# A change to a kernel

A Trainium2 kernel in raw Bass. Each change is traced through the code before it is run; then its result is given, and at the end why.

## The inputs

From the reference program:

~~~python
D_MODEL = 1024
BATCH = 1
SEQ = 1024
DEPTH = 2
DEC_BATCH = 1
DEC_SEQ = 512
PAST_LEN = 128
GRID_W = 64
NA_HEADS = 8
NA_HEAD_DIM = 64
NA_WIN_ROWS = 8
NA_WIN_COLS = 16
NA_W = NA_HEADS * NA_HEAD_DIM
CONV_CH = 512
CONV_WIDTH = 31
MLA_HEADS = 8
MLA_NOPE = 64
MLA_ROPE = 32
MLA_V = 64
Q_LORA = 256
KV_LORA = 128
ROPE_THETA = 10000.0
ATTN_BLOCK = 128
MLA_W = MLA_HEADS * MLA_V
FNET_GROUPS = 4
FNET_GROUP_DIM = 128
FNET_W = FNET_GROUPS * FNET_GROUP_DIM
PLE_DIM = 256
EPS = 1e-6
N_EVEN = (DEPTH + 1) // 2
N_ODD = DEPTH // 2
EVEN_SPLITS = (NA_W, NA_W, NA_W, NA_W, CONV_CH, CONV_CH, CONV_CH)
ODD_SPLITS = (Q_LORA, KV_LORA, MLA_ROPE, MLA_W, FNET_W, FNET_W)
EVEN_IN = sum(EVEN_SPLITS)
ODD_IN = sum(ODD_SPLITS)
kernel_name = "hybrid_natten_conformer_mla_fnet_encoder"
_drawn_inputs = setup_inputs
def setup_inputs(seed: int = 0) -> dict:
    key = jax.random.key(seed)
    ks = jax.random.split(key, 24)
    f32 = jnp.float32
    def nrm(k, shape, fan_in):
        return jax.random.normal(k, shape, f32) * (fan_in ** -0.5)
    def gain(k, shape):
        return 1.0 + 0.02 * jax.random.normal(k, shape, f32)
    return {
        "x_prompt": jax.random.normal(ks[0], (BATCH, SEQ, D_MODEL), f32),
        "x_sample": jax.random.normal(ks[1], (DEC_BATCH, DEC_SEQ, D_MODEL), f32),
        "p_prompt": jax.random.normal(ks[2], (DEPTH, BATCH, SEQ, PLE_DIM), f32),
        "p_sample": jax.random.normal(ks[3], (DEPTH, DEC_BATCH, DEC_SEQ, PLE_DIM), f32),
        "g_pre": gain(ks[4], (DEPTH, D_MODEL)),
        "g_post": gain(ks[5], (DEPTH, D_MODEL)),
        "w_ple": nrm(ks[6], (DEPTH, PLE_DIM, D_MODEL), PLE_DIM),
        "w_ple_gate": nrm(ks[7], (DEPTH, D_MODEL, D_MODEL), D_MODEL),
        "w_in_e": nrm(ks[8], (N_EVEN, D_MODEL, EVEN_IN), D_MODEL),
        "rpb": 0.1 * jax.random.normal(ks[9], (N_EVEN, NA_HEADS, 2 * NA_WIN_ROWS - 1, 2 * NA_WIN_COLS - 1), f32),
        "dw_w": nrm(ks[10], (N_EVEN, CONV_WIDTH, CONV_CH), CONV_WIDTH),
        "dw_b": 0.02 * jax.random.normal(ks[11], (N_EVEN, CONV_CH), f32),
        "cln_g": gain(ks[12], (N_EVEN, CONV_CH)),
        "cln_b": 0.02 * jax.random.normal(ks[13], (N_EVEN, CONV_CH), f32),
        "w_out_e": nrm(ks[14], (N_EVEN, NA_W + CONV_CH, D_MODEL), NA_W + CONV_CH),
        "w_in_o": nrm(ks[15], (N_ODD, D_MODEL, ODD_IN), D_MODEL),
        "q_norm_g": gain(ks[16], (N_ODD, Q_LORA)),
        "kv_norm_g": gain(ks[17], (N_ODD, KV_LORA)),
        "w_uq": nrm(ks[18], (N_ODD, Q_LORA, MLA_HEADS * (MLA_NOPE + MLA_ROPE)), Q_LORA),
        "w_ukv": nrm(ks[19], (N_ODD, KV_LORA, MLA_HEADS * (MLA_NOPE + MLA_V)), KV_LORA),
        "w_out_o": nrm(ks[20], (N_ODD, MLA_W + FNET_W, D_MODEL), MLA_W + FNET_W),
    }
def setup_inputs(seed=0):
    import zlib
    import numpy as np
    out = dict(_drawn_inputs(seed))
    spreads = {}
    factors = {'g_post': 2.951,
     'rpb': 3.265,
     'cln_g': 3.467,
     'cln_b': 3.714,
     'q_norm_g': 8.0,
     'kv_norm_g': 8.0}
    for name, (base, spread) in spreads.items():
        noise = np.random.default_rng([zlib.crc32(name.encode()), seed]).standard_normal(out[name].shape)
        drawn = base * np.exp(spread * noise) if base else spread * noise
        out[name] = __import__('jax').numpy.asarray(drawn.astype(out[name].dtype))
    for name, factor in factors.items():
        out[name] = (out[name] * factor).astype(out[name].dtype)
    return out
~~~

## The kernel

This version passes the check below. Parts that the changes do not touch are left out, as marked.

~~~python
from contextlib import ExitStack
import concourse.bass as bass
from concourse import mybir
import numpy as np
F32 = mybir.dt.float32
F32R = mybir.dt.float32r
ALU = mybir.AluOpType
ACT = mybir.ActivationFunctionType
AX = mybir.AxisListType
P = 128
D = 1024
SEQS = (1024, 512)
TOK = sum(SEQS)
NT = TOK // P
NB = TOK // 512
KC = D // P
# ... lines 17 to 21 left out
GRID = 64
TAPS = 31
PAD = TAPS // 2
EPS = 1e-6
BIG = 1e30
PAIRCOLS = KC * HALF
QCOLS = PAIRCOLS // 4
PAIRS = ["u0", "q", "v", "u1", "k", "ga", "gb",
         "out0_a", "out0_b", "gate0_a", "gate0_b",
         "lat", "gc", "f", "gd",
         "up", "dft",
         "out1_a", "out1_b", "gate1_a", "gate1_b"]
PIDX = {n: i for i, n in enumerate(PAIRS)}
QBASE = [4 * i for i in range(len(PAIRS) + 1)]
THREE = ((0, 0), (0, 1), (1, 0))
class Ctx:
    def __init__(self, nc, stack):
# ... lines 39 to 50 stand in the diff
        return s
    def renew_semaphores(self):
        self.nc.clear_and_free_semaphores(self.sems)
        self.nc.all_engine_barrier()
        self.sems = []
    def dram(self):
        d = lambda name, *shape: self.nc.dram_tensor(name, list(shape), F32).ap()
        self.q = d("q_parts", 2, HALF, TOK)
        self.k = d("k_parts", 2, HALF, TOK)
        self.v = d("v_by_window", GRID, 4, TOK // (4 * GRID), HALF)
        self.gate_a = d("gate_a", TOK, HALF)
        self.gate_b = d("gate_b", TOK, HALF)
        self.conv = d("conv_fm", 4, P, TOK)
        self.attn = [d(f"attn{l}", TOK, HALF) for l in range(2)]
        self.o = d("o_half", TOK, HALF)
        self.x1 = d("x1", TOK, D)
        self.x2 = d("x2", TOK, D)
# ... lines 68 to 75 left out
        self.dmix = d("fnet_out", 4, P, TOK)
# ... lines 77 to 86 left out
def split_quarter(g, pool, n):
# ... lines 88 to 90 left out
    lo = g.W[1][:, pair % 2, off:off + QCOLS]
# ... lines 92 to 95 left out
    pool.tensor_tensor(lo, raw, hi.bitcast(F32), ALU.subtract).then_inc(g.w_ready, 1)
# ... lines 97 to 99 left out
def wait_pair(g, pe, name):
    pe.wait_ge(g.w_ready, QBASE[PIDX[name] + 1])
# ... lines 102 to 104 left out
def w_at(g, name, part, lo, n):
    return g.W[part][:, PIDX[name] % 2, lo:lo + n]
def rms_scale(pool, g, ss, n, done, base):
    w = ss.shape[-1]
    pool.tensor_scalar(ss, ss, 1.0 / n, EPS, ALU.mult, ALU.add).then_inc(done, 1)
    pool.wait_ge(done, base + 1)
    pool.tensor_tensor(ss, ss, g.mhalf[:, 0:1].broadcast_to([P, w]), ALU.pow).then_inc(done, 1)
def prologue(g):
    nc = g.nc
    with ExitStack() as st:
# ... lines 115 to 133 left out
        @g.cur.gpsimd
# ... lines 135 to 141 left out
        @g.cur.scalar
# ... lines 143 to 158 left out
        @g.cur.vector
# ... lines 160 to 174 left out
        @g.cur.tensor
# ... lines 176 to 188 left out
def project(g, pe, name, fm, order, psum, unit0, free, done, banks=8):
    for j in range(12):
# ... lines 191 to 204 left out
        mm.then_inc(done, 1)
FM_ORDER = [(c, b) for c in range(4) for b in range(NB)]
U_ORDER = [(2 * cc + s, b) for cc in range(2) for b in range(NB) for s in range(2)]
def in_even(g):
    nc = g.nc
    names = ["u0", "q", "v", "u1", "k", "ga", "gb"]
    with ExitStack() as st:
# ... lines 212 to 221 left out
        stored = [g.sem(f"ie_stored{i}") for i in range(4)]
# ... lines 223 to 255 left out
        def hi_out(s, u):
            return sum(32 if kinds[v] == "v" else 16 for v in range(u) if hi_slot[v] is not None and hi_slot[v] % 4 == s)
# ... lines 258 to 287 left out
        def _(sp):
# ... lines 289 to 291 left out
            for u, kd in enumerate(kinds):
# ... lines 293 to 296 left out
                if kd in ("copy", "gate"):
                    sp.wait_ge(ev_dve, by_dve[u + 1])
                    sp.dma_start(dest(u, 1), stage[:, slot[u] % 4]).then_inc(stored[slot[u] % 4], 16)
# ... lines 300 to 308 left out
            for i in range(4):
                sp.wait_ge(stored[i], 16 * (sum(x in ("copy", "gate") for x in kinds) // 4))
# ... lines 311 to 313 left out
        @g.cur.gpsimd
# ... lines 315 to 321 left out
        @g.cur.scalar
# ... lines 323 to 342 left out
        @g.cur.vector
        def _(dve):
# ... lines 345 to 358 left out
            def gate_unit(u):
# ... lines 360 to 362 left out
                if s >= 4:
                    dve.wait_ge(stored[s % 4], 16 * (s // 4))
# ... lines 365 to 382 left out
            def lo_unit(u):
                sl, n = slot[u] % 4, names[u // 12]
                dve.wait_ge(ev_act, by_act[u + 1])
                if slot[u] >= 4:
                    dve.wait_ge(stored[sl], 16 * (slot[u] // 4))
# ... lines 388 to 399 left out
        @g.cur.tensor
# ... lines 401 to 405 left out
class Pipeline:
    CREDITS = {"scored": 0, "minned": 2, "exped": 0, "turned": 3, "hi": 0, "lo": 2, "weighed": NG + 1,
# ... lines 408 to 455 left out
def natten(g):
    nc = g.nc
    with ExitStack() as st:
# ... lines 459 to 468 left out
        S = sb("s", [P, 3, 384])
# ... lines 470 to 484 left out
        hi, lo, weighed, copied, back, inverted, normed = [sem(n) for n in ("hi", "lo", "weighed", "copied", "back", "inverted", "normed")]
# ... lines 486 to 543 left out
        @g.cur.gpsimd
# ... lines 545 to 569 left out
        @g.cur.tensor
        def _(pe):
# ... lines 572 to 583 left out
            def turn(j):
                u, a = j // 2, j % 2
                pe.wait_ge(exped, j + 1)
                if a == 0 and u >= 2:
                    pe.wait_ge(lo, u - 1)
# ... lines 589 to 591 left out
            def weigh(u):
                h, i = u // NA_U, u % NA_U
                v = lambda cw, rb: V[:, h % 2, 6 * cw + rb]
                pe.wait_ge(lo, u + 1)
# ... lines 596 to 634 left out
        @g.cur.scalar
# ... lines 636 to 660 left out
        @g.cur.vector
        def _(dve):
# ... lines 663 to 681 left out
            def low(u):
# ... lines 683 to 685 left out
                dve.tensor_tensor(at(1), ps_t[:, u % 2, :, 0:n], at(0).bitcast(F32), ALU.subtract).then_inc(lo, 1)
# ... lines 687 to 712 left out
def out_proj(g, l):
# ... lines 714 to 717 left out
    with ExitStack() as st:
# ... lines 719 to 724 left out
        gpost = sb("gpost", [P, D])
        ost = sb("ost", [P, 2, HALF])
        orl = sb("orl", [P, 2, HALF])
        bn = sb("bn", [P, 2, 6])
        mv = sb("mv", [P, 2, 2])
        ss = sb("ss", [P, 2, NT])
        ps_o = st.enter_context(nc.psum_tensor(pre + "ps_o", [P, 2, HALF], F32))
        ps_t = st.enter_context(nc.psum_tensor(pre + "ps_t", [P, 2, D], F32))
        ps_n = st.enter_context(nc.psum_tensor(pre + "ps_n", [P, 2, HALF], F32))
        sem = lambda n: g.sem(pre + n)
        rows_in, cln_in, gpost_in = [sem("rows_in0"), sem("rows_in1")], sem("cln_in"), sem("gpost_in")
        conv_in = [sem("conv_in0"), sem("conv_in1")]
        conv_t, stats, yrow, tanhed, urow = sem("conv_t"), sem("stats"), sem("yrow"), sem("tanhed"), sem("urow")
        cln_ready, mixed = sem("cln_ready"), sem("mixed")
        turned, hi, lo, mm_done = sem("turned"), sem("hi"), sem("lo"), sem("mm")
        staged, squared = sem("staged"), sem("squared")
        pooled = sem("pooled")
# ... lines 742 to 747 stand in the diff
        fm_rows = lambda s: inb[:, s, 2].rearrange("p (c t) -> p c t", c=4)
        @g.block(pre + "phase").sync
        def _(sp):
            def load_conv(t):
                if t >= 2:
                    sp.wait_ge(conv_t, t - 1)
                sp.dma_start(fm_rows(t % 2), g.conv[:, :, t * P:(t + 1) * P].rearrange("c p t -> p c t")).then_inc(conv_in[t % 2], 16)
            if l == 0:
                load_conv(0)
                for i in range(2):
                    sp.dma_start(cln[:, i], g.cln[i:i + 1, :].broadcast_to([P, HALF])).then_inc(cln_in, 16)
            def load(t):
                s = t % 2
                if t >= 2:
                    sp.wait_ge(mixed, (2 if l == 0 else 1) * (t - 1))
                    if l == 1:
                        sp.wait_ge(lo, 2 * (t - 1))
# ... lines 765 to 772 left out
            for i in range(NT + lag):
# ... lines 774 to 782 left out
                if t >= 0:
                    sp.wait_ge(staged, t + 1)
                    sp.dma_start(tiles_of(g.o, t), ost[:, t % 2]).then_inc(stored[t % 2], 16)
# ... lines 786 to 788 left out
            def load_x(t):
                s = t % 2
                if t < 2:
                    sp.wait_ge(mixed, (2 if l == 0 else 1) * NT)
                    if l == 1:
                        sp.wait_ge(lo, 2 * NT)
                    sp.wait_ge(stored[s], 16 * NT // 2)
# ... lines 796 to 801 left out
            for t in range(NT):
                sp.wait_ge(x1_rows, 3 * (t + 1))
                sp.dma_start(tiles_of(g.x1, t), inb[:, t % 2, 2:4].rearrange("p a c -> p (a c)")).then_inc(x1_stored[t % 2], 16)
# ... lines 805 to 808 left out
            for i in range(2):
                sp.wait_ge(x1_stored[i], 16 * NT // 2)
        @g.cur.gpsimd
        def _(pool):
            def mix_a(t):
# ... lines 814 to 817 left out
                pool.tensor_tensor(mix[:, s, 0:HALF], inb[:, s, 0], inb[:, s, 1], ALU.mult).then_inc(mixed, 1)
            second = list(quarters(f"out{l}_b"))
            for step in range(-4, NT):
# ... lines 821 to 825 left out
                if 0 <= t < NT:
                    mix_a(t)
                    if l == 0:
                        pool.wait_ge(urow, t + 1)
                        pool.tensor_tensor(mix[:, t % 2, HALF:D], yb[:, t % 2], inb[:, t % 2, 3], ALU.mult).then_inc(mixed, 1)
# ... lines 831 to 841 left out
        @g.cur.scalar
        def _(act):
# ... lines 844 to 856 left out
            for step in range(-4, NT):
# ... lines 858 to 865 left out
                if step >= 0:
                    t = step
                    act.wait_ge(mm_done, t + 1)
                    if t >= 2:
                        act.wait_ge(stored[t % 2], 16 * (t // 2))
# ... lines 871 to 879 left out
        @g.cur.vector
        def _(dve):
            def split_lo(t, n):
# ... lines 883 to 888 left out
                dve.tensor_tensor(at(1, 0, k), ps_t[:, s, 0:k * P].rearrange("p (k c) -> p k c", c=P), at(0, 0, k).bitcast(F32),
                                  ALU.subtract).then_inc(lo, 1)
                if k == 4:
                    dve.wait_ge(hi, base + 2)
                    dve.tensor_tensor(at(1, 4, 8), inb[:, s, 2].rearrange("p (k c) -> p k c", c=P), at(0, 4, 8).bitcast(F32),
                                      ALU.subtract).then_inc(lo, 1)
            for step in range(-4, NT):
# ... lines 896 to 911 left out
                if l == 0 and 0 <= t < NT:
                    y = yb[:, t % 2]
                    dve.wait_ge(pooled, 2 * (t + 1))
                    if t >= 2:
                        dve.wait_ge(mixed, 2 * (t - 1))
# ... lines 917 to 924 left out
            for step in range(NT + 2):
                if step < NT:
# ... lines 927 to 931 left out
                    if t >= 2:
                        dve.wait_ge(x1_stored[s], 16 * (t // 2))
# ... lines 934 to 940 left out
        @g.cur.tensor
        def _(pe):
            def product(t, c):
                name = f"out{l}_" + "ab"[c]
                n = c * NT + t
                if c == 0:
                    pe.wait_ge(lo, (1 if l == 0 else 2) * (t + 1))
# ... lines 948 to 960 left out
            for step in range(-4, NT):
# ... lines 962 to 970 left out
                if 0 <= t < NT:
                    pe.wait_ge(mixed, (2 if l == 0 else 1) * (t + 1))
                    if t >= 2:
                        pe.wait_ge(lo, (1 if l == 0 else 2) * (t - 2) + 1)
# ... lines 975 to 977 left out
            for step in range(NT + 2):
                if step < NT:
                    product(step, 1)
                if step >= 2:
# ... lines 982 to 984 left out
                    pe.wait_ge(lo, base if t < 2 else base + t - 1)
                    rows_turned(pe, inb[:, t % 2, 2:4].rearrange("p a c -> p (a c)"), ps_t[:, t % 2], g.ident[:], 8).then_inc(turned, 1)
        g.end()
def gate(g, l):
# ... lines 989 to 991 left out
    with ExitStack() as st:
        sb = lambda name, shape, dt=F32: st.enter_context(nc.sbuf_tensor(pre + name, shape, dt))
        x1 = sb("x1", [P, 3, HALF])
        th = sb("tanh", [P, 2, HALF])
        x2 = sb("x2", [P, 3, HALF])
        pw_raw, pp_raw = sb("w_ple_raw", [P, 2 * HALF]), sb("p_raw", [P, 2, PLE])
        pw = [sb("w_ple_hi", [P, 2, 2 * HALF], F32R), sb("w_ple_lo", [P, 2, 2 * HALF], F32R)]
        pp = [sb("p_hi", [P, 2, PLE], F32R), sb("p_lo", [P, 2, PLE], F32R)]
        if l == 0:
            h = sb("h", [P, 2, D])
            gpre = sb("gpre", [P, D])
        ss = sb("ss", [P, 2, NT])
        ps = st.enter_context(nc.psum_tensor(pre + "ps", [P, 2, HALF], F32))
        ps_p = st.enter_context(nc.psum_tensor(pre + "ps_p", [P, 2, HALF], F32))
        ps_t = st.enter_context(nc.psum_tensor(pre + "ps_t", [P, 2, D], F32))
        sem = lambda n: g.sem(pre + n)
        rows_in, gpre_in, x2a_in = [sem(f"rows_in{i}") for i in range(3)], sem("gpre_in"), [sem("x2a_in0"), sem("x2a_in1")]
        pw_in, pw_split, pp_in, pp_split, ple_mm = sem("pw_in"), sem("pw_split"), [sem("pp_in0"), sem("pp_in1")], sem("pp_split"), sem("ple_mm")
        mm_done, tanhed, x2_rows, squared, pooled = sem("mm"), sem("tanhed"), sem("x2_rows"), sem("squared"), sem("pooled")
# ... lines 1011 to 1016 stand in the diff
        @g.block(pre + "phase").sync
# ... lines 1018 to 1023 stand in the diff
            def load(u):
                c, t, s = u // NT, u % NT, u % 3
                if u >= 3:
                    sp.wait_ge(x2_rows, 2 * (u - 2))
                cols = slice(c * HALF, (c + 1) * HALF)
                sp.dma_start(x1[:, s], tiles_of(g.x1, t)[:, cols]).then_inc(rows_in[s], 16)
                if u >= 2:
                    sp.wait_ge(pp_split, 2 * (u - 1))
                sp.dma_start(pp_raw[:, u % 2], g.p_fm[l, t]).then_inc(pp_in[u % 2], 16)
            def load_x2a(t):
                sp.wait_ge(stored[t % 3], 16 * (t // 3 + 1))
                if t >= 2:
                    sp.wait_ge(turned, t - 1)
                sp.dma_start(h[:, t % 2, 0:HALF], tiles_of(g.x2, t)[:, 0:HALF]).then_inc(x2a_in[t % 2], 16)
            for u in range(2):
                load(u)
            for u in range(U):
                if u + 2 < U:
# ... lines 1042 to 1049 left out
                sp.wait_ge(x2_rows, 2 * (u + 1))
                c, t = u // NT, u % NT
                sp.dma_start(tiles_of(dst, t)[:, c * HALF:(c + 1) * HALF], x2[:, u % 3]).then_inc(stored[u % 3], 16)
                if l == 0 and c == 1:
                    load_x2a(t)
            for i in range(3):
                sp.wait_ge(stored[i], 16 * U // 3)
        @g.cur.gpsimd
        def _(pool):
# ... lines 1059 to 1071 left out
            for u in range(U):
                pool.wait_ge(pp_in[u % 2], 16 * (u // 2 + 1))
                if u >= 2:
                    pool.wait_ge(ple_mm, u - 1)
                split(pp_raw[:, u % 2], [x[:, u % 2] for x in pp], pp_split, 2 * u)
                if u == 8:
                    pool.wait_ge(pw_in, 32)
                    split(pw_raw[:], [x[:, 1] for x in pw], pw_split, 2)
                if u in (2, 3, 4, 5):
                    split_quarter(g, pool, second.pop(0))
                t = u - NT - 2
                if l == 0 and t >= 0:
                    rms(t)
                    if t % 3 == 0:
                        split_quarter(g, pool, after.pop(0))
            if l == 0:
                for t in range(NT - 2, NT):
# ... lines 1089 to 1094 stand in the diff
                    if u >= 2 and l == 0:
                        act.wait_ge(squared, u - 1)
                    elif u >= 2:
                        act.wait_ge(x2_rows, 2 * (u - 2) + 1)
                    act.activation(th[:, u % 2], ps[:, u % 2], ACT.Tanh, scale=0.5).then_inc(tanhed, 1)
                if l == 0 and 1 <= u <= U:
                    v = u - 1
                    act.wait_ge(x2_rows, 2 * (v + 1))
                    act.activation(th[:, v % 2], x2[:, v % 3], ACT.Square, accum_out=ss[:, v // NT, v % NT:v % NT + 1]).then_inc(squared, 1)
                t = u - NT - 2
                if l == 0 and 0 <= t < NT:
                    split_hi(act, t)
        @g.cur.vector
        def _(dve):
            def split_lo(t):
                dve.wait_ge(hi, t + 1)
                at = lambda part: g.XT[part][:, :, t * P:(t + 1) * P]
                dve.tensor_tensor(at(1), ps_t[:, t % 2].rearrange("p (k c) -> p k c", c=P), at(0).bitcast(F32),
                                  ALU.subtract).then_inc(lo, 1)
# ... lines 1114 to 1123 left out
            for u in range(U + 3):
                if u < U:
# ... lines 1126 to 1129 left out
                    if u >= 3:
                        dve.wait_ge(stored[s], 16 * (u // 3))
                        if l == 0:
                            dve.wait_ge(squared, u - 2)
                    dve.scalar_tensor_tensor(x2[:, s], th[:, u % 2], 1.0, ps_p[:, u % 2], ALU.add, ALU.mult).then_inc(x2_rows, 1)
                    dve.wait_ge(x2_rows, 2 * u + 1)
                    dve.scalar_tensor_tensor(x2[:, s], x2[:, s], 0.5, x1[:, s], ALU.mult, ALU.add).then_inc(x2_rows, 1)
# ... lines 1137 to 1140 left out
        @g.cur.tensor
        def _(pe):
            for u in range(U + 3):
                c, t = u // NT, u % NT
                if u < U:
# ... lines 1146 to 1158 left out
                    if u >= 2:
                        pe.wait_ge(x2_rows, 2 * (u - 2) + 1)
# ... lines 1161 to 1166 left out
                if l == 0 and 0 <= v < NT:
                    pe.wait_ge(h_rows, 2 * (v + 1))
                    if v >= 2:
                        pe.wait_ge(lo, v - 1)
                    rows_turned(pe, h[:, v % 2], ps_t[:, v % 2], g.ident[:], 8).then_inc(turned, 1)
        g.end()
def in_odd(g):
# ... lines 1174 to 1177 left out
    with ExitStack() as st:
# ... lines 1179 to 1183 left out
        tmp = sb("tmp", [P, 2, ROPE])
        ps = st.enter_context(nc.psum_tensor("io_ps", [P, 7, HALF], F32))
        junk = st.enter_context(nc.psum_tensor("io_junk", [P, HALF], F32))
        sem = lambda n: g.sem("io_" + n)
        mm_done, copied, tanhed, gated, squared, pooled, latent_ops, rope_in = (
            sem("mm"), sem("copied"), sem("tanhed"), sem("gated"), sem("squared"), sem("pooled"), sem("latent_ops"), sem("rope_in"))
        stored = [sem(f"stored{i}") for i in range(4)]
        NBANK = 7
        kinds = [k for n in names for k in [{"lat": "lat", "gc": "gate", "f": "copy", "gd": "gate"}[n]] * 12]
        n_copy = [sum(k != "gate" for k in kinds[:i]) for i in range(len(kinds) + 1)]
        n_gate = [sum(k == "gate" for k in kinds[:i]) for i in range(len(kinds) + 1)]
        LAT = 5
        def dest(u):
            n, j = names[u // 12], u % 12
            if n in ("lat", "gc"):
                return tiles_of(g.lat if n == "lat" else g.gate_c, j)
            c, b = FM_ORDER[j]
# ... lines 1201 to 1206 stand in the diff
                if j % 2 == 0 and j < 8:
                    load_quarter(g, sp, QBASE[i + 1] + j // 2)
                if kd == "lat":
                    sp.wait_ge(latent_ops, LAT * (u + 1))
                elif kd == "copy":
                    sp.wait_ge(copied, n_copy[u + 1])
                else:
                    sp.wait_ge(gated, n_gate[u + 1])
                sp.dma_start(dest(u), stage[:, u % 4]).then_inc(stored[u % 4], 16)
            for i in range(4):
                sp.wait_ge(stored[i], 16 * len(kinds) // 4)
        @g.cur.gpsimd
        def _(pool):
            qs = list(quarters("gc"))
            for t in range(NT):
                pool.wait_ge(squared, 2 * (t + 1))
                rms_scale(pool, g, ss[:, t, :], 1, pooled, 2 * t)
                if t % 2 == 1 and qs:
                    split_quarter(g, pool, qs.pop(0))
            for i, n in ((1, "f"), (2, "gd"), (3, "up")):
                for q in quarters(n):
                    if q == quarters(n)[0]:
                        pool.wait_ge(mm_done, 12 * i)
# ... lines 1230 to 1235 stand in the diff
                    if n:
                        act.wait_ge(squared, n)
                    act.activation(junk[:, a:b], ps[:, t % NBANK, a:b], ACT.Square, scale=(b - a) ** -0.5,
                                   accum_out=ss[:, t, i:i + 1]).then_inc(squared, 1)
            for u, kd in enumerate(kinds):
                act.wait_ge(mm_done, u + 1)
                if kd == "gate":
                    i = n_gate[u]
                    if i >= 2:
                        act.wait_ge(gated, i - 1)
                    act.activation(th[:, i % 2], ps[:, u % NBANK], ACT.Tanh, scale=0.5).then_inc(tanhed, 1)
                else:
                    if kd == "lat":
                        squares(u)
                    if u >= 4:
                        act.wait_ge(stored[u % 4], 16 * (u // 4))
                    act.copy(stage[:, u % 4], ps[:, u % NBANK]).then_inc(copied, 1)
        @g.cur.vector
        def _(dve):
            dve.wait_ge(rope_in, 16)
            for u, kd in enumerate(kinds):
                x = stage[:, u % 4]
                if kd == "lat":
                    dve.wait_ge(copied, n_copy[u + 1])
                    dve.wait_ge(pooled, 2 * (u + 1))
                    n = LAT * u
                    dve.tensor_tensor(tmp[:, 0], x[:, R0:R0 + ROPE], rope[:, u, 0:ROPE], ALU.mult).then_inc(latent_ops, 1)
                    dve.tensor_tensor(tmp[:, 1], x[:, R0 + ROPE:R0 + 2 * ROPE], rope[:, u, ROPE:], ALU.mult).then_inc(latent_ops, 1)
                    dve.tensor_scalar(x[:, 0:NQ], x[:, 0:NQ], ss[:, u, 0:1], None, ALU.mult).then_inc(latent_ops, 1)
                    dve.tensor_scalar(x[:, NQ:R0], x[:, NQ:R0], ss[:, u, 1:2], None, ALU.mult).then_inc(latent_ops, 1)
                    dve.wait_ge(latent_ops, n + 2)
                    dve.tensor_tensor(x[:, R0 + DH:R0 + DH + ROPE], tmp[:, 0], tmp[:, 1], ALU.add).then_inc(latent_ops, 1)
                    dve.wait_ge(latent_ops, n + 5)
                elif kd == "gate":
                    i = n_gate[u]
                    dve.wait_ge(tanhed, i + 1)
                    if u >= 4:
                        dve.wait_ge(stored[u % 4], 16 * (u // 4))
# ... lines 1274 to 1279 stand in the diff
                else:
                    pe.wait_ge(copied, n_copy[v + 1])
        @g.cur.tensor
        def _(pe):
            for i, n in enumerate(names):
                project(g, pe, n, n in ("f", "gd"), FM_ORDER, ps, 12 * i, free, mm_done, NBANK)
        g.end()
def latent(g):
    nc = g.nc
    with ExitStack() as st:
        sb = lambda name, shape, dt=F32: st.enter_context(nc.sbuf_tensor("la_" + name, shape, dt))
        rows = sb("rows", [P, 2, 4, HALF])
        L = [sb("hi_part", [P, 3, TOK], F32R), sb("lo_part", [P, 3, TOK], F32R)]
        kr = sb("kr", [P, TOK])
        stage = sb("stage", [P, 3, TOK])
        qscale = sb("qscale", [P, TOK])
# ... lines 1296 to 1299 left out
        rows_in, consts_in, turned, hi, lo = [sem(f"rows_in{t}") for t in range(NT)], sem("consts_in"), sem("turned"), sem("hi"), sem("lo")
        mm_done, by_act, by_dve = sem("mm"), sem("by_act"), sem("by_dve")
        stored, kr_stored = [sem(f"stored{i}") for i in range(3)], sem("kr_stored")
# ... lines 1303 to 1310 left out
        @g.block("latent").sync
        def _(sp):
# ... lines 1313 to 1322 left out
            for n in quarters("dft"):
                load_quarter(g, sp, n)
            sp.wait_ge(lo, 4 * NB)
            sp.dma_start(g.kr, kr[DH:DH + ROPE, :]).then_inc(kr_stored, 16)
            for i, (kind, n) in enumerate(groups):
# ... lines 1328 to 1332 left out
                elif kind == "k":
# ... lines 1334 to 1336 left out
                sp.dma_start(dst, src).then_inc(stored[i % 3], 16)
            for i in range(3):
                sp.wait_ge(stored[i], 16 * len(range(i, len(groups), 3)))
            sp.wait_ge(kr_stored, 16)
        @g.cur.gpsimd
        def _(pool):
            for n in quarters("dft"):
                split_quarter(g, pool, n)
        @g.cur.scalar
        def _(act):
# ... lines 1347 to 1352 left out
            for i, (kind, n) in enumerate(groups):
                if kind == "q":
                    continue
                if i >= 3:
                    act.wait_ge(stored[i % 3], 16 * (i // 3))
# ... lines 1358 to 1362 left out
        @g.cur.vector
        def _(dve):
            dve.wait_ge(consts_in, 32)
            for b in range(NB):
                for k in range(4):
                    r = 4 * b + k
                    cols = slice(b * 512, (b + 1) * 512)
                    if k < 3:
                        dve.wait_ge(hi, 3 * b + k + 1)
                        dve.scalar_tensor_tensor(L[1][:, k, cols], ps_t[:, r % 4], latg[:, k:k + 1], L[0][:, k, cols].bitcast(F32),
                                                 ALU.mult, ALU.subtract).then_inc(lo, 1)
                    else:
                        dve.wait_ge(turned, r + 1)
                        dve.tensor_copy(kr[:, cols], ps_t[:, r % 4]).then_inc(lo, 1)
            for i, (kind, n) in enumerate(groups):
                if kind != "q":
                    continue
                if i >= 3:
                    dve.wait_ge(stored[i % 3], 16 * (i // 3))
# ... lines 1382 to 1386 left out
        @g.cur.tensor
        def _(pe):
            for b in range(NB):
                for k in range(4):
                    r = 4 * b + k
                    if r >= 4:
                        pe.wait_ge(lo, r - 3)
# ... lines 1394 to 1399 left out
            pe.wait_ge(lo, 4 * NB)
            for i, (kind, n) in enumerate(groups):
                for j in range(3):
# ... lines 1403 to 1407 left out
                    for a, m in THREE:
                        if kind == "v":
                            terms.append((L[a][:, 2, (3 * n + j) * P:(3 * n + j + 1) * P], w_at(g, "up", m, 2560, 512)))
                        elif kind == "k":
# ... lines 1412 to 1446 left out
def fnet(g, ml):
    nc = g.nc
    with ExitStack() as st:
# ... lines 1450 to 1455 left out
        yh = sb("y_half", [1, 2, 2, P])
        a_sb = sb("a", [P, 2, HALF])
        S = sb("s", [P, TOK])
        dft_ch = sb("dft_ch", [P, 2 * P])
        falt = sb("falt", [P, 4, 2])
        alt = sb("alt", [1, HALF])
        ps_y = st.enter_context(nc.psum_tensor("fn_ps_y", [P, 2, HALF], F32))
        ps_yh = st.enter_context(nc.psum_tensor("fn_ps_yh", [P, HALF], F32))
        ps_a = st.enter_context(nc.psum_tensor("fn_ps_a", [P, 2, HALF], F32))
        ps_b = st.enter_context(nc.psum_tensor("fn_ps_b", [P, 2, HALF], F32))
        ps_half = st.enter_context(nc.psum_tensor("fn_ps_half", [P, HALF], F32))
        sem = lambda n: g.sem("fn_" + n)
        consts_in, f_in, gd_in = sem("consts_in"), [sem("f_in0"), sem("f_in1")], [sem("gd_in0"), sem("gd_in1")]
        odd_zero, folded, y_mm, y_hi, y_lo, yh_done = sem("odd_zero"), sem("folded"), sem("y_mm"), sem("y_hi"), sem("y_lo"), sem("yh_done")
        a_mm, b_mm, half_mm, a_copied, half_copied, unfolded = (
            sem("a_mm"), sem("b_mm"), sem("half_mm"), sem("a_copied"), sem("half_copied"), sem("unfolded"))
        mixed, stored = sem("mixed"), [sem("stored0"), sem("stored1")]
        NGR = 4
        FOLDS, ROUNDS = 8, NT // 4
        SEQ = [(0, SEQS[0]), (SEQS[0], SEQS[1])]
        @g.block("fnet").sync
        def _(sp):
            def load(c):
                if c >= 2:
                    sp.wait_ge(y_mm, (ROUNDS + 1) * (c - 1))
                sp.dma_start(f[:, c % 2], g.f[c]).then_inc(f_in[c % 2], 16)
            def load_gate(c):
                if c >= 2:
                    sp.wait_ge(stored[c % 2], 32 * (c // 2))
                sp.dma_start(gd[:, c % 2], g.gate_d[c]).then_inc(gd_in[c % 2], 16)
            load(0)
            for dst, src in ((dft_ch[:], g.c_dft_ch), (alt[:], g.c_alt)):
                sp.dma_start(dst, src).then_inc(consts_in, 16)
            ml.load_rope(g, sp)
            load(1)
            ml.load(g, sp, 0, slice(0, DH))
            load_gate(0)
            load_gate(1)
            for c in range(2, NGR):
                load(c)
            for c in range(NGR):
                for i, (t0, n) in enumerate(SEQ):
                    sp.wait_ge(mixed, 2 * c + i + 1)
                    sp.dma_start(g.dmix[c, :, t0:t0 + n], gd[:, c % 2, t0:t0 + n]).then_inc(stored[c % 2], 16)
                if c + 2 < NGR:
                    load_gate(c + 2)
            for i in range(2):
                sp.wait_ge(stored[i], 32 * NGR // 2)
        @g.cur.gpsimd
# ... lines 1505 to 1507 left out
        @g.cur.vector
        def _(dve):
# ... lines 1510 to 1532 left out
            def unfold(c):
                for i, (t0, n) in enumerate(SEQ):
# ... lines 1535 to 1537 left out
                    if i == 0 and c:
                        dve.wait_ge(mixed, 2 * c)
# ... lines 1540 to 1543 left out
            def gated(c, i):
# ... lines 1545 to 1548 left out
                dve.tensor_tensor(gd[:, c % 2, t0:t0 + n], S[:, t0:t0 + n], gd[:, c % 2, t0:t0 + n], ALU.mult).then_inc(mixed, 1)
            fold(0)
            fold(1)
            for c in range(NGR + 1):
                if c < NGR:
                    split_lo(c)
                if 1 <= c and c + 1 < NGR:
# ... lines 1556 to 1558 left out
        @g.cur.scalar
        def _(act):
# ... lines 1561 to 1572 left out
            def middle(c):
                for i, (t0, n) in enumerate(SEQ):
# ... lines 1575 to 1580 left out
                    if i == 0 and c:
                        act.wait_ge(mixed, 2 * c)
                    act.activation(S[:, t0 + m:t0 + m + 1], ps_half[:, i:i + 1], ACT.Copy, scale=0.5 * (n * P) ** -0.5).then_inc(half_copied, 1)
            for c in range(NGR + 1):
                if c < NGR:
# ... lines 1586 to 1588 left out
        @g.cur.tensor
        def _(pe):
# ... lines 1591 to 1598 left out
                        pe.wait_ge(y_lo, i - 1)
                    for j in range(2):
                        for e in range(2):
                            mm = pe.matmul(ps_y[:, i % 2, (2 * j + e) * P:(2 * j + e + 1) * P],
                                           EO[:, c % 2, e, (2 * r + j) * P:(2 * r + j + 1) * P], dft_ch[:, e * P:(e + 1) * P],
                                           start=True, stop=True)
                    mm.then_inc(y_mm, 1)
                if c:
                    pe.wait_ge(yh_done, 2 * c)
                for i, (t0, n) in enumerate(SEQ):
                    mm = pe.matmul(ps_yh[0:1, i * P:(i + 1) * P], f[:, c % 2, t0 + n // 2:t0 + n // 2 + 1], dft_ch[:, 0:P],
                                   start=True, stop=True)
                mm.then_inc(y_mm, 1)
            def tokens(c):
                s = c % 2
                pe.wait_ge(y_lo, ROUNDS * (c + 1))
                pe.wait_ge(yh_done, 2 * (c + 1))
# ... lines 1616 to 1621 stand in the diff
                    nk = m // P
                    if i == 0:
                        table = lambda e, part, k: w_at(g, "dft", part, (e * nk + k) * m, m)
                    else:
                        table = lambda e, part, k: w_at(g, "up", part, 3072 + (e * nk + k) * m, m)
                    k0 = t0 // 2 // P
                    for e, dst, done in ((0, ps_a, a_mm), (1, ps_b, b_mm)):
                        if w >= 2:
                            if e == 0:
                                pe.wait_ge(a_copied, w - 1)
                            else:
                                pe.wait_ge(unfolded, 2 * (w - 1))
                        if e == 0:
                            pe.matmul(dst[:, w % 2, 0:m], yh[:, s, i], alt[:, 0:m], start=True, stop=False)
                        for k in range(nk):
                            for a, b in THREE:
                                mm = pe.matmul(dst[:, w % 2, 0:m], Y[a][:, s, k0 + k, e], table(e, b, k),
                                               start=e == 1 and k + a + b == 0, stop=k == nk - 1 and a == 1)
                        mm.then_inc(done, 1)
            for c in range(NGR + 1):
                if c < NGR:
# ... lines 1643 to 1648 left out
def mla(g, ml):
    nc = g.nc
    with ExitStack() as st:
        sb = lambda name, shape, dt=F32: st.enter_context(nc.sbuf_tensor("mla_" + name, shape, dt))
        S = sb("s", [P, 2, 2 * HALF])
# ... lines 1654 to 1658 left out
        ps_s = st.enter_context(nc.psum_tensor("mla_ps_s", [P, 2, 2 * HALF], F32))
# ... lines 1660 to 1681 left out
                store(bass.ds(pair * 2 * DH, 2 * DH))
            for n in quarters("out1_a"):
                load_quarter(g, sp, n)
            for q, tiles in ((4, slice(0, 8)), (NG, slice(8, NT))):
                pl.wait(sp, "normed", (HEADS - 1) * NG + q)
                store(slice(HALF - 2 * DH, HALF), tiles)
            sp.wait_ge(attn_out, 16 * (HEADS // 2 + 1))
        @g.cur.gpsimd
        def _(pool):
            with pool.Fori(0, HEADS // 2 - 1) as pair:
                for s in (1, 2):
                    pl.wait(pool, "weighed", pair * 2 * NG + (s - 1) * NG)
                    ml.prep(g, pool, pair * 2 + s, s % 2)
            pl.wait(pool, "weighed", (HEADS - 2) * NG)
            ml.prep(g, pool, HEADS - 1, 1)
            for n in quarters("out1_a"):
                split_quarter(g, pool, n)
        @g.cur.tensor
        def _(pe):
            pl.give(pe, "turned", "weighed", "back")
            def scores(h, j):
                t, s = j % NT, j // NT
                if t == 0:
                    pe.wait_ge(ml.prepped, h * ml.PREPS + (s + 1) * ml.PREPS)
                pl.wait(pe, "exped", h * NT + (j - 1))
                for half in range(KEYS[t][1] // 4):
                    k0 = KEYS[t][0] * P + half * 512
                    for a, m in THREE:
                        mm = pe.matmul(ps_s[:, j % 2, half * 512:(half + 1) * 512], ml.Q[a][:, s, t * P:(t + 1) * P],
                                       ml.K[m][:, s, k0:k0 + 512], start=a + m == 0, stop=a == 1)
                mm.then_inc(pl["scored"], 1)
            def turn(h, j, b):
                if b == 0:
                    pl.wait(pe, "exped", h * NT + (j + 1))
                q = bat(j) + b
                pl.wait(pe, "lo", h * nb + (q - 1))
                for i in range(4):
                    tr = pe.transpose(ps_t[:, q % 2, i * P:(i + 1) * P], S[:, j % 2, (4 * b + i) * P:(4 * b + i + 1) * P], g.ident[:])
                tr.then_inc(pl["turned"], 1)
            def weigh(h, q, half):
                if half == 0:
                    pl.wait(pe, "lo", h * nb + bat(2 * q + 2))
# ... lines 1724 to 1735 left out
                    if live(step - 2):
                        turn(h, step - 2, 0)
                    if live(step - 4 - step % 2):
                        weigh(h, (step - 4) // 2, step % 2)
                    if live(step - 2) and ML_BATCHES[(step - 2) % NT] == 2:
                        turn(h, step - 2, 1)
                    if step % 2 and live(step - 7):
                        pe_back(pe, h * NG, (step - 7) // 2)
            pair_loop(pe, body)
        @g.cur.scalar
        def _(act):
            pl.give(act, "copied", "exped")
            def exp(h, j):
                pl.wait(act, "minned", h * NT + (j + 1))
                w = KEYS[j % NT][1] * P
                act.activation(S[:, j % 2, 0:w], ps_s[:, j % 2, 0:w], ACT.Exp, bias=mins[:, j % 3:j % 3 + 1], scale=-1.0,
                               accum_out=sums[:, j % NT // 2, j % 2:j % 2 + 1]).then_inc(pl["exped"], 1)
            def hi(h, j):
                if j % 2 == 0:
                    pl.wait(act, "weighed", h * NG + (j // 2 - 1))
                for b in range(ML_BATCHES[j % NT]):
                    q = bat(j) + b
                    pl.wait(act, "turned", h * nb + (q + 1))
                    act.copy(PT[0][:, j // 2 % 2, 4 * b:4 * b + 4, j % 2 * P:(j % 2 + 1) * P],
                             ps_t[:, q % 2].rearrange("p (c k) -> p c k", k=P)).then_inc(pl["hi"], 1)
            def body(h, steps, live):
                for step in steps:
                    if live(step - 2):
                        hi(h, step - 2)
                    if step % 2 and live(step - 5):
                        act_copy(act, h * NG, (step - 5) // 2)
                    if live(step):
                        exp(h, step)
            pair_loop(act, body)
        @g.cur.vector
        def _(dve):
            pl.give(dve, "lo", "normed")
            def minimum(h, j):
                pl.wait(dve, "scored", h * NT + (j + 1))
                dve.tensor_reduce(mins[:, j % 3:j % 3 + 1], ps_s[:, j % 2, 0:KEYS[j % NT][1] * P], AX.X, ALU.min).then_inc(pl["minned"], 1)
            def lo(h, j):
                for b in range(ML_BATCHES[j % NT]):
# ... lines 1778 to 1780 left out
                    dve.tensor_tensor(at(1), ps_t[:, q % 2].rearrange("p (c k) -> p c k", k=P), at(0).bitcast(F32),
                                      ALU.subtract).then_inc(pl["lo"], 1)
            def body(h, steps, live):
                for step in steps:
# ... lines 1785 to 1791 left out
                    if live(step - 2):
                        lo(h, step - 2)
            pair_loop(dve, body)
        g.end()
def build(nc, io, phases=99):
    with ExitStack() as stack:
# ... lines 1798 to 1808 left out
        g.zero3 = g.zero[:].rearrange("p (a b) -> p a b", a=1).broadcast_to([P, NT, DH])
        g.zero3v = g.zero[:].rearrange("p (a b) -> p a b", a=1).broadcast_to([P, 24, DH])
        g.mhalf = g.sb("minus_half", [P, 1])
        ring_sem = lambda name: nc.alloc_semaphore(name=name)
        g.raw_loaded = [ring_sem("raw_loaded0"), ring_sem("raw_loaded1")]
        g.w_hi, g.w_ready = ring_sem("w_hi"), ring_sem("w_ready")
        def with_rows(name, *fs):
            with nc.sbuf_tensor(f"{name}_xt_hi", [P, KC, TOK], F32R) as hi, nc.sbuf_tensor(f"{name}_xt_lo", [P, KC, TOK], F32R) as lo:
                g.XT = [hi, lo]
                for f in fs:
                    f()
        def with_operands(*fs):
            with ExitStack() as st:
                ml = Operands(g, st)
                for f in fs:
                    f(g, ml)
        steps = [
# ... lines 1826 to 1837 stand in the diff
    def pair(*parts):
        a = np.concatenate([chunks(x) for x in parts], axis=1)
        return np.concatenate([a, np.zeros((P, PAIRCOLS - a.shape[1]), np.float32)], axis=1)
    p_fm = np.concatenate([f["p_prompt"][:, 0], f["p_sample"][:, 0]], 1).reshape(2, NT, P, PLE // P, P).transpose(0, 1, 4, 3, 2)
    w_ple = f["w_ple"].reshape(2, PLE // P, P, 2, HALF).transpose(0, 2, 3, 1, 4)
    we, wo = f["w_in_e"][0], f["w_in_o"][0]
    q, k, v, ga, ua, ub, gb = np.split(we, 7, axis=1)
    cq, ckv, kr, gc, fi, gd = np.split(wo, [256, 384, 416, 928, 1440], axis=1)
    swap = lambda w: np.concatenate([w[..., ROPE // 2:], w[..., :ROPE // 2]], -1)
    uq = f["w_uq"][0].reshape(256, HEADS, DH + ROPE)
    uq = np.concatenate([uq, swap(uq[..., DH:])], -1).reshape(256, HEADS * P)
    ukv = f["w_ukv"][0].reshape(P, HEADS, 2 * DH)
    un, uv = ukv[..., :DH].reshape(P, 512), ukv[..., DH:].reshape(P, 512)
    ublk = lambda c: [ub[:, c * P:(c + 1) * P], ua[:, c * P:(c + 1) * P]]
    by = {
        "u0": pair(np.concatenate(ublk(0) + ublk(1), 1)), "u1": pair(np.concatenate(ublk(2) + ublk(3), 1)),
        "q": pair(q), "v": pair(v), "k": pair(k), "ga": pair(ga), "gb": pair(gb),
# ... lines 1855 to 1862 left out
    def dft(n, fn):
        a = np.arange(n // 2)
        return (fn(2 * np.pi * (np.outer(a, a) % n) / n) * 0.5 / np.sqrt(n * P)).astype(np.float32)
    by["up"] = pair(uq, un, uv, dft(512, np.cos), dft(512, np.sin))
    by["dft"] = pair(dft(1024, np.cos), dft(1024, np.sin))
# ... lines 1868 to 1921 left out
~~~

## The check

Each version is built for the chip and then run in the instruction-level simulator with its race detector on. The run must end, and the outputs must be finite and agree with the reference within bounds. A version can fail by a data race, a semaphore race, a deadlock, NaN or inf, wrong values, a read of memory that it has not written, or a refusal by the build. The simulator fills memory that was never written with NaN and refuses most reads of bytes that still belong to an earlier tile.

## Change 1, to the kernel above

~~~diff
--- before.py
+++ after.py
@@ -39,12 +39,17 @@
         self.nc = nc
         self.stack = stack
         self.sems = []
+        self.cur = None
     def block(self, name):
-        self.cm = self.nc.Block()
-        self.cur = self.cm.__enter__()
+        if self.cur is None:
+            self.cm = self.nc.Block()
+            self.cur = self.cm.__enter__()
         return self.cur
     def end(self):
+        pass
+    def close(self):
         self.cm.__exit__(None, None, None)
+        self.cur = None
     def sem(self, name):
         s = self.nc.alloc_semaphore(name=name)
         self.sems.append(s)
@@ -742,6 +747,8 @@
         x1_rows = sem("x1_rows")
         stored, x_in, x1_stored = [[sem(f"{n}{i}") for i in range(2)] for n in ("stored", "x_in", "x1_stored")]
         n_in = 3
+        g.x1_out = [(s, 16 * NT // 2) for s in x1_stored]
+        g.rows_split = (lo, (3 if l == 1 else 2) * NT)
         L_CONV, L_Y, L_MIX, L_TURN = (4, 3, 2, 1) if l == 0 else (0, 0, 2, 1)
         pool0 = 2 * NT if l == 0 else 0
         nxt = f"gate{l}_a"
@@ -1011,6 +1018,8 @@
         stored = [sem(f"stored{i}") for i in range(3)]
         h_rows, turned, hi, lo = sem("h_rows"), sem("turned"), sem("hi"), sem("lo")
         U = 2 * NT
+        g.h_split = (lo, NT)
+        g.x2_done = (x2_rows, 2 * U)
         def split_hi(act, t):
             act.wait_ge(turned, t + 1)
             act.copy(g.XT[0][:, :, t * P:(t + 1) * P], ps_t[:, t % 2].rearrange("p (k c) -> p k c", c=P)).then_inc(hi, 1)
@@ -1018,6 +1027,7 @@
         def _(sp):
             first = list(quarters(f"gate{l}_b"))
             nxt = list(quarters("lat")) if l == 0 else []
+            sp.wait_ge(*g.rows_split)
             sp.dma_start(pw_raw[:], g.w_ple[l, :, 0]).then_inc(pw_in, 16)
             if l == 0:
                 sp.dma_start(gpre[:], g.g_pre_row.broadcast_to([P, D])).then_inc(gpre_in, 16)
@@ -1089,6 +1099,8 @@
                     rms(t)
         @g.cur.scalar
         def _(act):
+            for done in g.x1_out:
+                act.wait_ge(*done)
             for u in range(U + 3):
                 if u < U:
                     act.wait_ge(mm_done, u + 1)
@@ -1201,6 +1213,7 @@
             return (g.f if n == "f" else g.gate_d)[c, :, b * 512:(b + 1) * 512]
         @g.block("in_odd").sync
         def _(sp):
+            sp.wait_ge(*g.h_split)
             sp.dma_start(rope[:], g.c_rope_k).then_inc(rope_in, 16)
             for u, kd in enumerate(kinds):
                 j, i = u % 12, PIDX[names[u // 12]]
@@ -1230,6 +1243,7 @@
                     split_quarter(g, pool, q)
         @g.cur.scalar
         def _(act):
+            act.wait_ge(*g.h_split)
             def squares(t):
                 for i, (a, b) in enumerate(((0, NQ), (NQ, R0))):
                     n = 2 * t + i
@@ -1274,6 +1288,12 @@
                     dve.scalar_tensor_tensor(x, th[:, i % 2], 1.0, ps[:, u % NBANK], ALU.add, ALU.mult).then_inc(gated, 1)
         def free(pe, u):
             v = u - NBANK
+            if u == 0:
+                pe.wait_ge(*g.x2_done)
+            if u < 4:
+                pe.wait_ge(g.h_split[0], u + 1)
+            elif u < 12:
+                pe.wait_ge(*g.h_split)
             if v >= 0:
                 if kinds[v] == "gate":
                     pe.wait_ge(gated, n_gate[v + 1])
@@ -1616,6 +1636,8 @@
                 pe.wait_ge(folded, FOLDS * (c + 1))
                 if c:
                     pe.wait_ge(half_copied, 2 * c)
+                else:
+                    wait_pair(g, pe, "dft")
                 pe.matmul(ps_half[:, 0:2], dft_ch[:, 0:P], falt[:, c], start=True, stop=True).then_inc(half_mm, 1)
                 for i, (t0, n) in enumerate(SEQ):
                     w, m = 2 * c + i, n // 2
@@ -1826,12 +1848,13 @@
             lambda: with_rows("l0in", lambda: prologue(g), lambda: in_even(g)),
             lambda: natten(g),
             lambda: with_rows("l0out", lambda: out_proj(g, 0), lambda: gate(g, 0), lambda: in_odd(g)),
-            lambda: (g.renew_semaphores(), latent(g)),
+            lambda: (g.close(), g.renew_semaphores(), latent(g)),
             lambda: with_operands(fnet, mla),
             lambda: with_rows("l1out", lambda: out_proj(g, 1), lambda: gate(g, 1)),
         ]
         for f in steps[:phases]:
             f()
+        g.close()
 def lay_out(inputs):
     f = {k: np.ascontiguousarray(np.asarray(v)) for k, v in inputs.items()}
     chunks = lambda w: w.reshape(-1, P, w.shape[-1]).transpose(1, 0, 2).reshape(P, -1)
~~~

### Trace

1. The hunks in order.
- `Ctx`: `block` opens a `Block` only when `cur` is None, `end` becomes `pass`, and `close` exits. Every phase boundary inside a group loses its block exit.
- `out_proj`: exports `g.x1_out` (two semaphores at 16 * 12 // 2 = 96) and `g.rows_split` (`lo`, 24 for l=0, 36 for l=1).
- `gate`: exports `g.h_split` = (`lo`, 12) and `g.x2_done` = (`x2_rows`, 48). SP waits `rows_split`; ACT waits `x1_out`.
- `in_odd`: SP and ACT wait `h_split`. In `free`, PE waits `x2_done` at u=0, `h_split` at u+1 for u<4, and full `h_split` for u=4..11.
- `fnet`: PE waits `wait_pair(g, pe, "dft")` before its first token products.
- `build`: `g.close()` before `renew_semaphores` and at the end. Two groups remain: prologue to in_odd, and latent to gate 1.

2. Are the new thresholds reachable? In `split_lo` of `out_proj`, `lo` gains 1 per tile for l=0 and 2 for l=1, since `if k == 4` adds a second increment. The gate's input rows add one more per tile: PE's later wait is `base + t - 1`. Totals are 2*12=24 and 3*12=36, matching the export. `x2_rows` gets two increments for each of U=24 units, giving 48. The gate's `lo` gains one per tile, giving 12. None of these needs an instruction that follows the wait, so no deadlock arises here.

3. Does closing before `renew_semaphores` matter? Semaphores of the first group are cleared only after `close()` and before `latent` opens a new block. The exported pairs of `out_proj` from layer 0 are replaced by `out_proj(g, 1)` before `gate(g, 1)` traces its waits. `gate(g, 1)` exports two pairs nobody reads. No stale handle is used.

4. Boundary out_proj to gate. SP ends with `sp.wait_ge(x1_stored[i], 16 * NT // 2)`, then waits `rows_split`, then loads `pw_raw`. ACT waits both `x1_stored` semaphores before it can write `th`, which may lie over `inb` while the x1 stores read it. DVE writes `x2` after `th`, hence after those waits. The gate's product needs `ps` to be free, and the deciding PE lines 1146 to 1158 are left out.

5. Boundary gate to in_odd, PSUM. Gate has `ps` (2 banks), `ps_p` (2) and `ps_t` (4), so with stack placement they are banks 0-1, 2-3 and 4-7. In_odd has `io_ps` in banks 0-6 and `junk` in bank 7. Unit 0 waits `x2_rows` at 48, so all reads of `ps` and `ps_p` are complete. Unit 4 enters bank 4 after `lo` reaches 12, by which time ACT's hi copy and DVE's subtraction of `ps_t` are complete. `junk` is written by ACT after the same 12. Unit u<4 reads XT tile u after `lo` reaches u+1. Middle trip: unit 2 uses bank 2 and tile 2 with `lo` at 3. SP's load of `rope` and ACT's write of `stage` follow `h_split`. This edge is covered.

6. Boundary latent to fnet. SP ends latent on `stored` and `kr_stored`, then issues `load(0)` and the consts. The folds and first products rely on those loads. The DFT split by Pool was covered by the block exit and now has `wait_pair(g, pe, "dft")`, placed before `tokens(0)` uses `w_at(g, "dft", ...)`. The writer behind `odd_zero` is left out and cannot be judged.

7. Boundary fnet to mla, which has no new wait. Does PE have to stop before writing `mla_ps_s`? Fnet fills all eight banks: `ps_y` 0-1, `ps_yh` 2, `ps_a` 3-4, `ps_b` 5-6, `ps_half` 7. `mla_ps_s` takes four banks. If it is the first PSUM tensor of `mla`, those are banks 0-3. Lines 1654 to 1658 are left out, but any four banks lie over fnet's tensors, all eight being taken.

8. The last token product runs by hand. For c=3, i=0, w=6 writes `ps_a[:, 0]` in bank 3 and increments `a_mm` to 7. For w=7, PE waits `a_copied` at 6 and `unfolded` at 12; these cover w=0..5 only. It writes `ps_a[:, 1]` and `ps_b[:, 1]`. No printed wait then asks for `a_copied` 7 or `unfolded` 14.

9. PE enters `scores(0, 0)`: the first wait is `ml.prepped` at `ml.PREPS`, raised by Pool for Q and K, with no printed link to the last `ps_a` reads. `pl.wait(pe, "exped", -1)` asks for no `exp`. Banks 0 and 1 were released by `y_lo` and `yh_done` in `tokens(3)`. For `scores(0, 1)` the wait is `exped` at count 0, which asks for no `exp` either. Its `half` loop writes `ps_s[:, 1, 512:1024]`, bank 3, while the copy of `ps_a[:, 0]` for w=6 has no edge to it. The Trainium skill's PSUM page says any two engines on one bank and quadrant at once collide, and the overview page says that engines synchronize only through semaphores. Could ACT order it? ACT's `exp` follows its fnet copies in FIFO, but `scores(0, 1)` needs no `exp`. The suspicion stays open into a race.

10. Boundary prologue to in_even. XT is written by the prologue's split and read by `project`. No export like `h_split` is added here, and the wait for layer 0 is not printed. The old barrier may have been the only order, but the deciding lines are left out.

11. Boundaries in_even to natten, natten to out_proj, and mla to out_proj: SP's final waits on the output stores precede the next phase's loads on that queue, and consumers follow those loads. Unprinted early memsets would be the exception.

12. Weighing. Step 5 is carefully ordered, and no step shows a deadlock. Step 9 shows PE reusing a PSUM bank with the last drain of w=6 unwaited; step 10 points the same way. The left-out lines of `mla` might hold an ordering wait, which limits confidence. The forecast is a data race, met first at whichever unguarded boundary the detector reaches.

Verdict before the run: it fails with a data race (chance of passing: 36 in 100).

### Result

The version failed with a data race.

~~~text
PsumBankConflict: PSUM bank conflict (core 0): PE WRITE(mla_ps_s) and the earlier Activation READ(fn_ps_a) both use PSUM bank 3, partitions 0-31, and nothing orders them: the earlier instruction is Activation instruction #574 and engine PE is only synchronized with Activation instructions through #573.
Prior Instruction I-12492 : ACT TensorCopy wait:S[fn_unfolded]>=10 out=[dt.float32@fn_a_set:[[1024, 128], [1, 512]]] in=[dt.float32@fn_ps_a_set:[[1024, 128], [1, 512]]]  update:S[fn_a_copied]++1
Current Instruction I-12940 :  PE Matmult out=[dt.float32@mla_ps_s_set+1536:[[2048, 128], [1, 512]]] in=[dt.float32r@ml_k_hi_set+512:[[3072, 128], [1, 512]], dt.float32r@ml_q_hi_set+128:[[3072, 128], [1, 128]]] start_tensor_calc=True stop_tensor_calc=False tile_size=(128, 128) tile_position=(0, 0) 
~~~

## Trying a fix

Step 9 found this fault: the Activation read #574 of `fn_ps_a` is the copy for w=6, and the PE write at `mla_ps_s_set+1536` is the second half of `scores(0, 1)` in bank 3. PE must wait for fnet's drains. `gd` stores have the same gap against ACT writes.

~~~diff
--- before.py
+++ after.py
@@ -1492,4 +1492,5 @@
         mixed, stored = sem("mixed"), [sem("stored0"), sem("stored1")]
         NGR = 4
+        g.fnet_out = [(x, 2 * NGR) for x in (a_copied, half_copied, mixed)] + [(x, 32 * NGR // 2) for x in stored]
         FOLDS, ROUNDS = 8, NT // 4
         SEQ = [(0, SEQS[0]), (SEQS[0], SEQS[1])]
@@ -1722,4 +1723,6 @@
         def _(pe):
             pl.give(pe, "turned", "weighed", "back")
+            for done in g.fnet_out:
+                pe.wait_ge(*done)
             def scores(h, j):
                 t, s = j % NT, j // NT
@@ -1768,4 +1771,6 @@
         def _(act):
             pl.give(act, "copied", "exped")
+            for done in g.fnet_out:
+                act.wait_ge(*done)
             def exp(h, j):
                 pl.wait(act, "minned", h * NT + (j + 1))
@@ -1793,4 +1798,6 @@
         def _(dve):
             pl.give(dve, "lo", "normed")
+            for done in g.fnet_out:
+                dve.wait_ge(*done)
             def minimum(h, j):
                 pl.wait(dve, "scored", h * NT + (j + 1))
~~~

PE enters `scores` only after 8 `a_copied`, 8 `half_copied`, 8 `mixed` and 64 on each `stored`, so all drains of fnet's banks are over. ACT and DVE wait the same, which keeps ACT's SBUF writes off running `gd` stores. All counts come from fnet alone, so no cycle is expected. The risk left is the mla to out_proj boundary or a left-out early write there, which the first fault may have hidden. Chance of passing: 77 in 100.

The patched version passed the check.

The pass confirms that the waits close the reported pair. It does not test the ACT and DVE waits alone, and their claim about `gd` guesses at a left-out layout. The patched version was not run on a chip. The patch cures the fault but adds more order than needed: PE needs no wait for 64 on either `stored`. It gives up the overlap of the first scores with fnet's last stores.

## Why change 1 failed

The rule is the simulator's: two engines that use one PSUM bank on the same partitions need an order between them. Before the change the block exit after `fnet` supplied it. The change turned `end` into `pass` and put no edge there.

A chip would be exposed too: the PSUM page of the Trainium skill gives a collision error with wrong data when such accesses overlap. Whether they overlap there is not run.

The trace in hindsight. The forecast was right, and steps 8 and 9 decided it. Step 7's layout guess, that `mla_ps_s` starts at bank 0, is confirmed by element 1536 lying in bank 3.

Step 12 says "step 10 points the same way". It does not: the patched version adds nothing between `prologue` and `in_even`, so the simulator finds an order there. Step 10 itself rested on left-out lines. Steps 7 to 9 looked only at PSUM between `fnet` and `mla`. The ACT and DVE waits of the patch are meant for SBUF there, and neither run shows a fault in SBUF. The doubts left in step 4 about the gate's `ps` and in step 6 about `odd_zero` are closed for the simulator by the same pass.

To carry over. When a block exit between two phases is removed, list for each PSUM bank and quadrant the last access of each engine in the old phase and the first access of each other engine in the new one. Do the same for SBUF bytes that are reused, DMAs and two accesses of one engine included, where at least one of the two accesses is a write. Check that the later access is ordered after the earlier one, for instance by a wait of its own engine or through a chain of waits. Waits inside a double-buffered loop can leave its final trips uncovered.
